# A change to a kernel

A Trainium2 kernel in Tile. Each change is traced through the code before it is run; then its result is given, and at the end why.

## The inputs

From the reference program:

~~~python
D_MODEL = 1024
BATCH = 1
SEQ = 256
DEPTH = 2
GLA_HEADS = 4
GLA_KEY = D_MODEL // 2
GLA_VAL = D_MODEL
GLA_DK = GLA_KEY // GLA_HEADS
GLA_DV = GLA_VAL // GLA_HEADS
GLA_GATE_RANK = 16
GLA_TAU = 16.0
GLA_CHUNK = 64
GLA_SPLITS = (GLA_KEY, GLA_KEY, GLA_VAL, GLA_VAL, GLA_GATE_RANK)
GLA_COLS = 2 * GLA_KEY + 2 * GLA_VAL + GLA_GATE_RANK
RWKV_DIM = D_MODEL // 2
RWKV_HEAD = 64
RWKV_HEADS = RWKV_DIM // RWKV_HEAD
RWKV_DECAY_RANK = 64
RWKV_A_RANK = 64
RWKV_G_RANK = 128
RWKV_SPLITS = (RWKV_DIM, RWKV_DECAY_RANK, RWKV_DIM, RWKV_DIM, RWKV_A_RANK, RWKV_G_RANK)
RWKV_COLS = 3 * RWKV_DIM + RWKV_DECAY_RANK + RWKV_A_RANK + RWKV_G_RANK
RWKV_LN_EPS = 64e-5
N_IN = GLA_COLS + RWKV_COLS + 2 * D_MODEL
FFN_DIM = ((8 * D_MODEL // 3 + 255) // 256) * 256
N_EXPERTS = 8
MOE_TOP_K = 2
MOE_FFN = 7 * D_MODEL // 2
N_DENSE = (DEPTH + 1) // 2
N_MOE = DEPTH // 2
NORM_EPS = 1e-6
kernel_name = 'hybrid_gla_rwkv7_moe_adaln'
~~~

The reference program's inputs, by name, type and shape:

~~~text
x: float32 [1, 256, 1024]
c: float32 [1, 1024]
w_ada: float32 [2, 1024, 6144]
b_ada: float32 [2, 6144]
ln1_g: float32 [2, 1024]
ln2_g: float32 [2, 1024]
w_in: float32 [2, 1024, 6928]
gla_alpha_up: float32 [2, 16, 512]
gla_alpha_b: float32 [2, 512]
gla_norm_g: float32 [2, 1024]
gla_w_o: float32 [2, 1024, 1024]
rwkv_mu: float32 [2, 1792]
rwkv_w0: float32 [2, 512]
rwkv_w2: float32 [2, 64, 512]
rwkv_a0: float32 [2, 512]
rwkv_a2: float32 [2, 64, 512]
rwkv_g2: float32 [2, 128, 512]
rwkv_k_k: float32 [2, 512]
rwkv_k_a: float32 [2, 512]
rwkv_r_k: float32 [2, 8, 64]
rwkv_lnx_g: float32 [2, 512]
rwkv_lnx_b: float32 [2, 512]
rwkv_w_o: float32 [2, 512, 1024]
w_out: float32 [2, 1024, 1024]
ffn_w1: float32 [1, 1024, 2816]
ffn_w3: float32 [1, 1024, 2816]
ffn_w2: float32 [1, 2816, 1024]
moe_router: float32 [1, 1024, 8]
moe_w1: float32 [1, 8, 1024, 3584]
moe_w3: float32 [1, 8, 1024, 3584]
moe_w2: float32 [1, 8, 3584, 1024]
lnf_g: float32 [1024]
~~~

## The kernel

This version passes the check below. Parts that the changes do not touch are left out, as marked.

~~~python
import math
from contextlib import ExitStack, nullcontext
import numpy as np
import concourse.bass as bass
import concourse.tile as tile
from concourse import mybir
F32 = mybir.dt.float32
F32R = mybir.dt.float32r
I32 = mybir.dt.int32
BF16 = mybir.dt.bfloat16
AF = mybir.ActivationFunctionType
ALU = mybir.AluOpType
AX = mybir.AxisListType
PSUM = bass.MemoryType.PSUM
P = 128
T = 256
D = 1024
KC = 8
L = 2
FFN = 2816
NF = FFN // P
MF = 3584
NJ = MF // 512
NE = 8
C_DECAY = 0.5 * math.exp(-0.5)
VEC = [("b_ada", 48), ("ln1", 8), ("ln2", 8), ("alpha_b", 4), ("norm_g", 8), ("mu", 14), ("w0", 4), ("a0", 4),
       ("k_k", 4), ("k_a", 4), ("r_k", 4), ("lnx_g", 4), ("lnx_b", 4)]
VOFF = {}
# ... lines 29 to 32 left out
NVEC = _o
XW = P + NE
CST = [("ident", 128), ("one", 1), ("blk", 128), ("amask", 128), ("iota", 128), ("rev", 8), ("trilx", 128)]
COFF = {}
# ... lines 37 to 40 left out
NCST = _o
NCST1 = COFF["trilx"][0]
GATE_SEQ = [("q", 0), ("k", 0), ("a", 0), ("a", 1), ("q", 1), ("k", 1), ("a", 2), ("a", 3), ("g", 0), ("g", 1),
            ("q", 2), ("k", 2), ("a", 4), ("a", 5), ("g", 2), ("g", 3), ("q", 3), ("k", 3), ("a", 6), ("a", 7),
            ("g", 4), ("g", 5), ("g", 6), ("g", 7)]
_A = [14 + n for n, (kind, _) in enumerate(GATE_SEQ) if kind == "a"]
PRE = [0, 1] + _A[:4]
NPRE = len(PRE)
def constants():
    c = np.zeros((P, NCST), np.float32)
    def put(n, a):
        c[:a.shape[0], COFF[n][0]:COFF[n][0] + a.shape[1]] = a
    i = np.arange(P)
    put("ident", np.eye(P))
    put("one", np.ones((P, 1)))
    put("blk", (i[:, None] // 64 == i[None, :] // 64).astype(np.float32))
    s, t = i[:, None] % 64, i[None, :] % 64
# ... lines 58 to 64 left out
def mtiles(w):
    k, m = w.shape[-2:]
    w = w.reshape(w.shape[:-2] + (k // P, P, m // P, P))
    n = w.ndim
    return np.transpose(w, tuple(range(n - 4)) + (n - 3, n - 2, n - 4, n - 1))
def cols(a):
    return np.swapaxes(a.reshape(a.shape[:-1] + (-1, P)), -1, -2)
def pack(inp):
# ... lines 73 to 93 left out
    t = np.stack([tl[n][:, :, i] for n, i in seq], 1)
    t = t.reshape(L, len(seq) // 2, 2, P, KC * P).transpose(0, 1, 3, 2, 4)
    o["win"] = np.ascontiguousarray(t).reshape(L, len(seq) // 2, P, 2048)
    w0 = np.stack([tl[n][0, :, i] for n, i in [seq[j] for j in PRE]], 2)
    o["win0"] = np.ascontiguousarray(w0.transpose(1, 0, 2, 3)).reshape(KC, P, NPRE * P)
# ... lines 99 to 104 left out
    o["alpha"] = f["gla_alpha_up"]
    def units(w, n):
        t = mtiles(w)
        l, _, m, k, _ = t.shape
        return np.ascontiguousarray(t.reshape(l, P, m // n, n, k * P).transpose(0, 2, 1, 3, 4)).reshape(
            l, m // n, P, n * k * P)
    o["wog"] = units(f["gla_w_o"], 2)
    o["wor"] = units(f["rwkv_w_o"], 4)
    o["wout"] = units(f["w_out"], 2)
    a, b = mtiles(f["ffn_w1"])[0], mtiles(f["ffn_w3"])[0]
    o["f13"] = np.ascontiguousarray(np.stack([a, b], 2).transpose(1, 0, 2, 3, 4)).reshape(NF, P, 2048)
# ... lines 116 to 124 left out
class K:
    def __init__(self, tc, A, ctx):
        self.tc, self.nc, self.A, self.ctx = tc, tc.nc, A, ctx
        self.cp = ctx.enter_context(tc.tile_pool(name="cp", bufs=1))
        self.ps = ctx.enter_context(tc.tile_pool(name="ps", bufs=1, space=PSUM))
        self.side = None
        self.late = []
        self.phase = 0
    def pj(self):
        return self.ps.tile([P, 512], F32, name="pj", bufs=3)
    def pc(self):
        return self.ps.tile([P, 512], F32, name="pc", bufs=2)
    def pg(self):
        return self.ps.tile([P, 512], F32, name="pg", bufs=2)
    def load_consts(self):
        nc, A, cp, st = self.nc, self.A, self.cp, self.st
        self.x = cp.tile([P, KC, T], F32, name="x")
        self.c = cp.tile([P, KC], F32, name="c")
        nc.sync.dma_start(self.c, A["cT"])
        nc.scalar.dma_start(self.x, A["xT"])
        self.vec = cp.tile([P, L, NVEC], F32, name="vec")
        nc.sync.dma_start(self.vec, A["vec"].rearrange("l p n -> p l n"))
        self.cst = cp.tile([P, NCST1], F32, name="cst")
        nc.scalar.dma_start(self.cst, A["cst"][:, :NCST1])
        self.bf = cp.tile([P, 2, P], BF16, name="bf")
        nc.gpsimd.memset(self.bf[:, 1], 1.0)
        self.router = cp.tile([P, KC * NE], F32, name="router")
        self.gmask = st.tile([P, P], I32, name="gmask")
        self.smask = st.tile([P, T], F32, name="smask")
        self.lnf = cp.tile([P, KC], F32, name="lnf")
        self.mod = [cp.tile([P, 48], F32, name=f"mod{l}") for l in range(L)]
        self.sbd = [st.tile([P, 4, P], F32, name=f"sbd{i}") for i in range(2)]
        for s in self.sbd:
            nc.gpsimd.memset(s, 0.0)
        self.att = st.tile([P, 2, P], F32, name="att0"), st.tile([P, 2, P], F32, name="att1")
        for a in self.att:
            nc.gpsimd.memset(a, 0.0)
        self.c32 = st.tile([P, KC, 32], F32, name="c32")
        sg = cp.tile([P, KC], F32, name="csg")
        nc.scalar.activation(sg, self.c, AF.Silu)
        nc.vector.tensor_copy(self.c32, sg[:, :, None].to_broadcast([P, KC, 32]))
    def load_late(self):
        nc, A = self.nc, self.A
        nc.scalar.dma_start(self.gmask, A["gmask"])
        nc.scalar.dma_start(self.smask, A["smask"])
        nc.scalar.dma_start(self.lnf, A["lnf"])
        nc.scalar.dma_start(self.router, A["router"])
        tri = self.cp.tile([P, P], F32, name="dg")
        nc.scalar.dma_start(tri, A["cst"][:, NCST1:])
        nc.vector.tensor_copy(self.bf[:, 0], tri)
    def k(self, n):
        a, b = COFF[n]
        return self.cst[:, a:b]
    def v(self, l, n, i=None):
        a, b = VOFF[n]
        if i is None:
            return self.vec[:, l, a:b]
        return self.vec[:, l, a + i:a + i + 1]
    def ahead(self):
        if self.todo:
            l, g, kc = self.todo.pop(0)
            w = self.st.tile([P, D], F32, name="araw", bufs=ARAW_BUFS)
            self.nc.sync.dma_start(w, self.A["wada"][l, kc * P:(kc + 1) * P, g * D:(g + 1) * D])
            self.units.append((l, g, kc, w))
    def pace(self, n):
        self.paced += n
        if self.paced >= PACE[self.phase]:
            self.paced -= PACE[self.phase]
            self.feed()
    def feed(self):
        nc = self.nc
        if self.late:
            self.late.pop(0)()
        if not self.units:
            self.ahead()
        if not self.units:
            return
        l, g, kc, w = self.units.pop(0)
        if kc == 0:
            self.acc = self.st.tile([P, D], F32, name="aacc", bufs=AACC_BUFS)
        acc = self.acc
        nc.gpsimd.tensor_tensor(w if kc else acc, w, self.c32[:, kc, 0:1].to_broadcast([P, D]), ALU.mult)
        if kc:
            nc.gpsimd.tensor_tensor(acc, acc, w, ALU.add)
        if kc == KC - 1:
            self.late = self.finish(l, g, acc)
        self.ahead()
    def finish(self, l, g, acc):
        nc = self.nc
        rows = []
        def sums():
            ps = self.ps.tile([P, 512], F32, name="ada")
            for j in range(4):
                nc.tensor.matmul(ps[32 * j:32 * j + 32, :T], self.k("one").to_broadcast([P, 32]),
                                 acc[:, j * T:(j + 1) * T], start=True, stop=True)
            rows.append(self.st.tile([P, T], F32, name="arows"))
            nc.scalar.activation(rows[0], ps[:, :T], AF.Copy)
        def turn():
            pt = self.ps.tile([P, 512], F32, name="ada")
            for b in range(2):
                nc.tensor.transpose(pt[:, b * P:(b + 1) * P], rows[0][:, b * P:(b + 1) * P], self.k("ident"))
            o = self.mod[l][:, g * 8:g * 8 + 8].rearrange("p (j b) -> p j b", j=4)
            a, _ = VOFF["b_ada"]
            nc.vector.tensor_tensor(
                o, pt[:, :T].rearrange("p (b j q) -> p j b q", b=2, j=4)[:, :, :, 0],
                self.vec[:, l, a + g * 8:a + g * 8 + 8].rearrange("p (j b) -> p j b", j=4), ALU.add)
            self.have = l * 6 + g
        return [sums, turn]
    def need(self, l, g):
        while self.have < l * 6 + g:
            if self.late:
                self.late.pop(0)()
            else:
                self.feed()
    def gain(self, l, which):
        self.need(l, 1 if which == 1 else 4)
        nc = self.nc
        A = self.cp.tile([P, KC], F32, name=f"gain{which}{l}")
        o = 8 if which == 1 else 32
        nc.vector.scalar_tensor_tensor(A, self.mod[l][:, o:o + 8], 1.0, self.v(l, f"ln{which}"), ALU.add, ALU.mult)
        sh = self.mod[l][:, 0:8] if which == 1 else self.mod[l][:, 24:32]
        return A, sh
    def stat_start(self):
        self.ss = self.pc()
    def stat(self, kc, pair=False, later=False):
        nc = self.nc
        sq = self.st.tile([P, T], F32, name="sq", bufs=2)
        nc.scalar.activation(sq, self.x[:, kc, :], AF.Square)
        if pair:
            if kc % 2 == 0:
                self.sq = sq
                return
            nc.vector.tensor_tensor(sq, sq, self.sq, ALU.add)
        def sums():
            for tt in range(2):
                nc.tensor.matmul(self.ss[:, tt:tt + 1], sq[:, tt * P:(tt + 1) * P], self.k("one"),
                                 start=kc < 2 - (not pair) and tt == 0, stop=kc == KC - 1, skip_group_check=True)
        if later:
            return sums
        sums()
    def rsq(self, src, n, scale=None, eps=None, floor=None):
        nc = self.nc
        w = self.cp.tile([P, 3, 16], F32, name="rsq", bufs=2)
        m, y, t = [w[:, i, :n] for i in range(3)]
        if floor is None:
            nc.vector.tensor_scalar(m, src, scale, eps, ALU.mult, ALU.add)
        else:
            nc.vector.tensor_scalar(m, src, floor, None, ALU.max)
        nc.vector.tensor_scalar(y.bitcast(I32), m.bitcast(I32), -0.5, float(0x5f200000), ALU.mult, ALU.add)
        for a, b in RSQ:
            nc.vector.tensor_tensor(t, y, y, ALU.mult)
            nc.vector.scalar_tensor_tensor(t, t, b, m, ALU.mult, ALU.mult)
            nc.vector.scalar_tensor_tensor(y, t, a, y, ALU.add, ALU.mult)
        return y
    def spread(self, out, cols):
        for tt in range(2):
            self.nc.tensor.matmul(out[:, tt * P:(tt + 1) * P], cols[tt], self.k("ident"), start=True, stop=True)
    def rstd(self):
        y = self.rsq(self.ss[:, :2], 2, 1.0 / D, 1e-6)
        rs = self.pc()[:, :T]
        self.spread(rs, [y[:, i:i + 1].to_broadcast([P, P]) for i in range(2)])
        return rs
    def split(self, src):
        nc = self.nc
        w = src.shape[-1]
        hi = self.st.tile([P, 512], F32R, name="hi", bufs=SPLIT_BUFS)
        lo = self.st.tile([P, 512], F32R, name="lo", bufs=SPLIT_BUFS)
        nc.scalar.activation(hi[:, :w], src, AF.Copy)
        nc.vector.tensor_tensor(lo[:, :w], src, hi[:, :w].bitcast(F32), ALU.subtract)
        return hi, lo
    def raw(self, ap, side=False):
        if side and self.side:
            w = self.side.tile([P, 2048], F32, name="raw2", bufs=4)
        else:
            w = self.st.tile([P, 2048], F32, name="raw", bufs=RAW_BUFS)
        if len(ap.shape) == 2:
            w = w[:, :ap.shape[1]]
        self.nc.sync.dma_start(w if len(ap.shape) == 2 else w.rearrange("p (a n) -> p a n", a=ap.shape[1]), ap)
        return w
    def project(self, w, act):
        nc = self.nc
        nk = w.shape[-1] // P
        self.pace(nk)
        o = self.pj()[:, :T]
        ah, al = act
        for g in range(0, nk, 4):
            hi, lo = self.split(w[:, g * P:(g + 4) * P])
            for i in range(4):
                kc = g + i
                s = slice(i * P, i * P + P)
                nc.tensor.matmul(o, hi[:, s], ah[:, kc, :], start=kc == 0, stop=False)
                nc.tensor.matmul(o, hi[:, s], al[:, kc, :], start=False, stop=False)
                nc.tensor.matmul(o, lo[:, s], ah[:, kc, :], start=False, stop=kc == nk - 1)
        return o
    def norm_split(self, kcs, gain, sh, rs, hh, hl, tmp):
        nc = self.nc
        for kc in kcs:
            t = tmp()
            nc.vector.scalar_tensor_tensor(t, self.x[:, kc, :], gain[:, kc:kc + 1], rs, ALU.mult, ALU.mult)
            nc.scalar.activation(hh[:, kc, :], t, AF.Identity, bias=sh[:, kc:kc + 1])
            nc.vector.scalar_tensor_tensor(hl[:, kc, :], t, sh[:, kc:kc + 1], hh[:, kc, :].bitcast(F32),
                                           ALU.add, ALU.subtract)
RSQ = ((1.68185903, -0.70388303), (1.5 + 4.755e-7, -0.5 - 1.585e-7))
RAW_BUFS = 3
HEAD = 2
WOUT = ((2, 'BT'), (3, 'TT'))
MOE_BUFS = 15
PLACES = [f"raw{i}" for i in range(6)] + ["acts", "late"] + [f"raw{i}" for i in range(6, MOE_BUFS)]
FIRST = ["acts", "late"] + [f"raw{i}" for i in (6, 7, 8, 4, 5, 12, 13, 14, 9, 10, 11, 2, 3, 1, 0)] + ["y"]
PACE = (18, 18, 18)
ARAW_BUFS = 2
AACC_BUFS = 2
SPLIT_BUFS = 5
R_BUFS = 6
G_BUFS = 9
SPLIT_MOE = 3
SUB = 1024
LOOK = 2
PRESPLIT = 3
DELAY = (2, 2, 4, 6, 6)
LAST = (1, 1, 2, 3, 3)
BACK = 6
SCATTER = (1, 2, 4, 5, 6, 7, 8, 9, 10, 11)
LOADS = {mybir.EngineType.SP}
ORDERED = {mybir.EngineType.PE, mybir.EngineType.DVE, mybir.EngineType.Activation}
def start(k, dp, hh, hl, tmp):
    nc, A = k.nc, k.A
    ps = k.rstd()
    rs = dp.tile([P, 512], F32, name="mis")[:, :T]
    nc.scalar.activation(rs, ps, AF.Copy)
    gain = k.cp.tile([P, KC], F32, name="gain10")
    ident, mod, b, ln = k.k("ident"), k.mod[0], k.v(0, "b_ada"), k.v(0, "ln1")
    slots = iter(("O", "UV", "BT", "TT", "AR", "BK", "vt"))
    acc = [k.pj() for _ in range(3)] + [k.pg() for _ in range(2)]
    wa, wi = {}, {}
    def load(a, i):
        if a == 0:
            w = dp.tile([P, 4096], F32, name="big")
            wa[a] = w[:, :2048], w[:, 2048:]
            for h in range(2):
                nc.sync.dma_start(wa[a][h], A["wad0"][a, h])
        elif a < 4:
            wa[a] = [k.raw(A["wad0"][a, h]) for h in range(2)]
        if i >= 0:
            for kc in (2 * i, 2 * i + 1):
                if kc < KC - 1:
                    wi[kc] = dp.tile([P, 2048], F32, name=next(slots))[:, :NPRE * P]
                    nc.sync.dma_start(wi[kc], A["win0"][kc])
                else:
                    wi[kc] = k.raw(A["win0"][kc])
    def scale(a):
        ps = k.ps.tile([P, 512], F32, name="ada")
        for h in range(2):
            for i in range(4):
                for j in range(4):
                    nc.tensor.matmul(ps[32 * j:32 * j + 32, :P], k.c32[:, 4 * h + i, :],
                                     wa[a][h][:, (4 * i + j) * P:(4 * i + j + 1) * P], start=h + i == 0,
                                     stop=h * i == 3)
        rows = k.st.tile([P, T], F32, name="arows")[:, :P]
        nc.scalar.activation(rows, ps[:, :P], AF.Copy)
        pt = k.ps.tile([P, 512], F32, name="ada")
        nc.tensor.transpose(pt[:, :P], rows, ident)
        for g in (1, 0):
            s = slice(8 * g + 2 * a, 8 * g + 2 * a + 2)
            nc.vector.tensor_tensor(mod[:, s], pt[:, 64 * g:64 * g + 64:32], b[:, s], ALU.add)
        s = slice(2 * a, 2 * a + 2)
        nc.vector.scalar_tensor_tensor(gain[:, s], mod[:, 8 + 2 * a:10 + 2 * a], 1.0, ln[:, s], ALU.add, ALU.mult)
        k.norm_split((2 * a, 2 * a + 1), gain, mod[:, 0:8], rs, hh, hl, tmp)
    def products(kc):
        for g in range(0, NPRE, 4):
            hi, lo = k.split(wi[kc][:, g * P:min(g + 4, NPRE) * P])
            for m in range(g, min(g + 4, NPRE)):
                o = acc[m // 2][:, m % 2 * T:m % 2 * T + T]
                q = slice((m - g) * P, (m - g + 1) * P)
                nc.tensor.matmul(o, hi[:, q], hh[:, kc, :], start=kc == 0 and m % 2 == 0, stop=False,
                                 skip_group_check=True)
                nc.tensor.matmul(o, hi[:, q], hl[:, kc, :], start=False, stop=False, skip_group_check=True)
                nc.tensor.matmul(o, lo[:, q], hh[:, kc, :], start=False, stop=kc == KC - 1, skip_group_check=True)
    load(0, -1)
    scale(0)
    for a in range(4):
# ... lines 406 to 409 left out
        products(2 * a + 1)
    return {i: acc[m // 2][:, m % 2 * T:m % 2 * T + T] for m, i in enumerate(PRE)}
def mixer(k, l):
    tc, nc, A = k.tc, k.nc, k.A
    ctx, loads = ExitStack(), ExitStack()
    dp = ctx.enter_context(tc.tile_pool(name=f"mix{l}", bufs=1, reuse_waits="tile"))
    loads.enter_context(tc.manual_schedule(engines=LOADS))
    def t1(w=T):
        return dp.tile([P, w], F32, name="t1" if w == T else f"t{w}", bufs=R_BUFS if w == T else 1)
    made = []
    def g1():
        return made.pop() if made else dp.tile([P, T], F32, name="g1", bufs=G_BUFS)
    V = lambda n, i: k.v(l, n, i)
    ident, blk = k.k("ident"), k.k("blk")
    sm = dp.tile([P, 1024], F32, name="sm")
    al = dp.tile([16, 512], F32, name="al")
    wpa = dp.tile([P, P], F32, name="wpa")
    dv = dp.tile([P, 26], F32, name="dv")
    hh = dp.tile([P, KC, T], F32R, name="hh")
    hl = dp.tile([P, KC, T], F32R, name="hl")
    pre = {} if l else start(k, dp, hh, hl, t1)
    W = {}
    def unit(u):
        if u not in W:
            W[u] = k.raw(A["win"][l, u])
        return W[u]
# ... lines 436 to 447 left out
    sgd = dp.tile([P, T], F32, name="sgd")
    pas = dp.tile([16, T], F32, name="pas")
    PC = dp.tile([P, 4, 4], F32, name="PC")
    O = dp.tile([P, 8, T], F32, name="O")
    big = dp.tile([P, 4096], F32, name="big")
    ff = dp.tile([P, 4, T], F32, name="ff")
    UV = dp.tile([P, 4, 8, 64], F32, name="UV")
    bv = dp.tile([P, 4, T], F32, name="bv")
    mis = dp.tile([P, 512], F32, name="mis")
    BT = dp.tile([P, 4, 512], F32, name="BT")
    TT = dp.tile([P, 32, 64], F32, name="TT")
    TW = dp.tile([P, 32, 32], F32, name="TW")
    zt = dp.tile([P, 240], F32, name="zt")
    AR = dp.tile([P, 4, 4, 2, 64], F32, name="AR")
# ... lines 462 to 465 left out
    ta = dp.tile([P, 8, T], F32, name="ta")
    gss = dp.tile([P, 8], F32, name="gss")
    made.append(g1())
    BK = dp.tile([P, 4, 4, 2, 64], F32, name="BK")
    vt = dp.tile([P, 2, 1024], F32, name="vt")
    act = (hh, hl)
    for i in [i for i in pre if i > 13]:
        nc.scalar.activation(ta[:, GATE_SEQ[i - 14][1]], pre.pop(i), AF.Tanh, scale=0.5)
    def tile_of(i):
        w = unit(i // 2)
        return w[:, (i % 2) * 1024:(i % 2) * 1024 + 1024]
    def proj(i):
        return pre.pop(i) if i in pre else k.project(tile_of(i), act)
    def shift(ps, i):
        o = t1()
        nc.scalar.activation(o, ps, AF.Identity, scale=omu[:, i:i + 1])
        nc.vector.scalar_tensor_tensor(o[:, 1:], ps[:, :T - 1], V("mu", i), o[:, 1:], ALU.mult, ALU.add)
        return o
    wdad = shift(proj(0), 12)
# ... lines 485 to 490 left out
    for kc in range(KC):
# ... lines 492 to 494 left out
        nc.tensor.matmul(pap[:16, :T], lo[:, s], hh[:, kc, :], start=False, stop=kc == KC - 1)
    nc.scalar.activation(pas, pap[:16, :T], AF.Copy)
    PP, IP, AI, KK = [big[:, i * 1024:(i + 1) * 1024].rearrange("p (h t) -> p h t", h=4) for i in range(4)]
    for hp in range(2):
# ... lines 499 to 521 left out
    ch = lambda a: a.rearrange("p (c t) -> p c t", c=4)
    def head_sums(ps, ht, sq):
        for tt in range(2):
            nc.tensor.matmul(ps[:, tt * 8 + 2 * ht:tt * 8 + 2 * ht + 2], sq[:, tt * P:(tt + 1) * P], blk[:, ::64],
                             start=ht == 0 and tt == 0, stop=ht == 3, skip_group_check=True)
    def head_cols(y, to):
        nc.scalar.activation(to.rearrange("p (i n) -> p i n", n=64), y[:, :, None].to_broadcast([P, 16, 64]), AF.Copy)
        return lambda ht: [to[:, (tt * 8 + 2 * ht) * 64:(tt * 8 + 2 * ht + 2) * 64] for tt in range(2)]
    pss = k.pc()
    def turned(vs, ht):
        pv = k.pc()
        for c in range(4):
            nc.tensor.transpose(pv[0:64, c * P:(c + 1) * P], vs[:, c * 64:(c + 1) * 64], ident)
        nc.scalar.activation(UV[0:64, :, 2 * ht:2 * ht + 2, :].rearrange("p c h v -> p c (h v)"),
                             pv[0:64].rearrange("p (c n) -> p c n", c=4), AF.Copy)
    vs = None
    for ht in range(4):
# ... lines 539 to 571 left out
    AT = dp.tile([P, 32, P], F32, name="big")
    am = k.k("amask")[:, None, :].to_broadcast([P, 4, P])
    for ht in range(4):
        for par in range(2):
# ... lines 576 to 580 left out
            nc.vector.tensor_tensor(AT[:, 2 * ht + par:32:8, :], pa_.rearrange("p (c n) -> p c n", c=4), am, ALU.mult)
        pt = k.pc()
        for c in range(4):
            nc.tensor.transpose(pt[:, c * P:(c + 1) * P], BK[:, ht, c].rearrange("p a t -> p (a t)"), ident)
        nc.scalar.activation(BT[:, :, ht * P:(ht + 1) * P], pt.rearrange("p (c n) -> p c n", c=4), AF.Copy)
    Z = dp.tile([P, 32, 32], F32, name="ff")
    nc.gpsimd.memset(TT[96:128, :, 0:32], 0.0)
    for q in range(2):
        s = slice(64 + 32 * q, 96 + 32 * q)
        nc.vector.transpose(Z[s], AT[s, :, 32 * q:32 * q + 32].rearrange("p m t -> p t m"))
    for s in range(1, 31):
        n = 31 - s
        zz = zt[64:128, :n * s].rearrange("p (t j) -> p t j", j=s)
        nc.vector.tensor_tensor(zz, Z[64:128, s + 1:, s:s + 1].to_broadcast([64, n, s]),
                                Z[64:128, s:s + 1, 0:s].to_broadcast([64, n, s]), ALU.mult)
        nc.vector.tensor_tensor(Z[64:128, s + 1:, 0:s], Z[64:128, s + 1:, 0:s], zz, ALU.add)
    nc.vector.memset(Z[64:128].rearrange("p t s -> p (t s)")[:, ::33], 1.0)
# ... lines 598 to 600 left out
    for half in range(2):
# ... lines 602 to 606 left out
        nc.scalar.activation(TW[96:128, half * 16:half * 16 + 16, :],
                             pw[96:128].rearrange("p (m s) -> p m s", m=16), AF.Copy)
    for half in range(2):
        pw = k.pc()
# ... lines 611 to 614 left out
        nc.scalar.activation(TT[64:96, half * 16:half * 16 + 16, 32:64],
                             pw[64:96].rearrange("p (m s) -> p m s", m=16), AF.Copy)
    Y = dp.tile([P, 4, T], F32, name="TW")
    PCb = lambda p, c: PC[64 * p:64 * p + 64, :, c:c + 1].to_broadcast([64, 4, 64])
    for c in range(4):
        S, Sn = k.sbd[c % 2], k.sbd[(c + 1) % 2]
# ... lines 621 to 625 left out
        for h in range(8):
            nc.tensor.matmul(px[64:128, h * 64:h * 64 + 64], AT[0:64, c * 8 + h, 0:64], UV[0:64, c, h, :],
                             start=c == 0 and h == 0, stop=True, skip_group_check=True)
        xs = mis
        nc.scalar.activation(xs[64:128], px[64:128], AF.Copy)
        pu = k.pc()
        for h in range(8):
# ... lines 633 to 635 left out
        if c < 3:
# ... lines 637 to 642 left out
            for p in range(2):
# ... lines 644 to 646 left out
                if c:
                    nc.vector.tensor_tensor(o, blkp, S[s, :, 64 * p:64 * p + 64], ALU.add)
                    nc.vector.tensor_tensor(o, o, PCb(p, c), ALU.mult)
                else:
                    nc.vector.tensor_tensor(o, blkp, PCb(p, c), ALU.mult)
        py = k.pc()
# ... lines 653 to 656 left out
        for h in range(8):
            ht, p = h // 2, h % 2
            nc.tensor.matmul(py[64 * p:64 * p + 64, ht * 64:ht * 64 + 64], UV[:, c, h, :], AT[:, c * 8 + h, 64:128],
                             start=c == 0 and ht == 0, stop=True, skip_group_check=True)
        nc.scalar.activation(Y[:, :, c * 64:c * 64 + 64], py[:, :T].rearrange("p (h t) -> p h t", h=4), AF.Copy)
    yhl = dp.tile([P, 8, T], F32R, name="AR")
    yh, yl = yhl[:, 0:4], yhl[:, 4:8]
# ... lines 664 to 673 left out
    for ht in range(4):
# ... lines 675 to 680 left out
        nc.vector.tensor_tensor(u, u, pg[:, :T], ALU.mult)
        nc.scalar.activation(yh[:, ht], u, AF.Copy)
        nc.vector.tensor_tensor(yl[:, ht], u, yh[:, ht].bitcast(F32), ALU.subtract)
    def values(half):
# ... lines 685 to 696 left out
        for tt in range(2):
            nc.scalar.activation(vt[:, tt, half * 512:half * 512 + 512], pv[tt], AF.Copy)
    def decays():
        e, zb = O[:, 0:4], O[:, 4:8]
# ... lines 701 to 715 left out
    def decay(h):
        eb, enb = g1(), g1()
        nc.scalar.activation(eb, lb[:, h], AF.Exp, scale=1.0 / 16)
        nc.scalar.activation(enb, lb[:, h], AF.Exp, scale=-1.0 / 16)
        return eb, enb
    def head(qp, eb):
        qe = g1()
        nc.vector.scalar_tensor_tensor(qe, qp, float(128 ** -0.5), eb, ALU.mult, ALU.mult)
        return qe
    def head2(h, kp, qe, eb, enb):
        ke = g1()
        nc.vector.tensor_tensor(ke, kp, enb, ALU.mult)
        kd = g1()
        nc.vector.tensor_tensor(ch(kd), ch(ke), ch(eb)[:, :, 63:64].to_broadcast([P, 4, 64]), ALU.mult)
        yield
        att = k.att[h % 2]
        pa_ = k.pg()
        for p in range(2):
            q = slice(p * P, p * P + P)
            nc.tensor.matmul(pa_[:, q], ke[:, q], qe[:, q], start=True, stop=True)
        nc.vector.copy_predicated(att, k.gmask[:, None, :].to_broadcast([P, 2, P]),
                                  pa_[:, :T].rearrange("p (a n) -> p a n", a=2))
        pt = k.pg()
        for p in range(2):
            q = slice(p * P, p * P + P)
            nc.tensor.transpose(pt[:, q], kd[:, q], ident)
        kdt = g1()
        nc.scalar.activation(kdt, pt[:, :T], AF.Copy)
        yield
        pk = [k.pg(), k.pg()]
# ... lines 746 to 749 left out
        Ss = [g1()]
        nc.scalar.activation(Ss[0], pk[0][:, :T], AF.Copy)
        for c, o in ((1, pk[1][:, :T]), (2, pk[0][:, T:])):
            S = g1()
# ... lines 754 to 757 left out
        for d in range(2):
            vs = slice(h * T + d * P, h * T + d * P + P)
            for p in range(2):
                nc.tensor.matmul(po[:, d * T + p * P:d * T + p * P + P], vt[:, p, vs], att[:, p, :],
                                 start=d == 0 and p == 0, stop=False, skip_group_check=True)
            for c in range(1, 4):
                nc.tensor.matmul(po[:, d * T + c * 64:d * T + c * 64 + 64], Ss[c - 1][:, d * P:(d + 1) * P],
                                 qe[:, c * 64:c * 64 + 64], start=False, stop=True, skip_group_check=True)
        po3 = po.rearrange("p (d t) -> p d t", d=2)
        nc.scalar.activation(O[:, 2 * h:2 * h + 2], po3, AF.Copy)
        pq = k.pg()
        sq = g1(), g1()
# ... lines 770 to 773 left out
        for tt in range(2):
            nc.tensor.matmul(pq[:, tt:tt + 1], sq[0][:, tt * P:(tt + 1) * P], k.k("one"), start=tt == 0, stop=True,
                             skip_group_check=True)
        nc.vector.tensor_copy(gss[:, 2 * h:2 * h + 2], pq[:, :2])
    def gate(i, pg):
        u = g1()
        nc.scalar.activation(u, pg, AF.Tanh, scale=0.5)
        nc.vector.scalar_tensor_tensor(u, u, 1.0, pg, ALU.add, ALU.mult)
        nc.vector.tensor_tensor(O[:, i], u, O[:, i], ALU.mult)
# ... lines 783 to 786 left out
    for n, (kind, i) in enumerate(GATE_SEQ):
        if (kind, i) == ("q", 2):
            values(1)
        if kind == "a" and not l and 14 + n in PRE:
            continue
        ps = proj(14 + n)
        for g in list(heads.values()):
            next(g, None)
        if kind == "q":
            qes[i] = head(ps, ebs[i][0])
        elif kind == "k":
            heads[i] = head2(i, ps, qes[i], *ebs[i])
            next(heads[i])
            if i < 3:
                ebs[i + 1] = decay(i + 1)
        elif kind == "a":
            nc.scalar.activation(ta[:, i], ps, AF.Tanh, scale=0.5)
        else:
            for _ in heads.pop(i // 2, ()):
                pass
            gate(i, ps)
    oh = dp.tile([P, 8, T], F32R, name="BK")
    ol = dp.tile([P, 8, T], F32R, name="vt")
    gsr = k.rsq(gss, 8, 1.0 / 256, 1e-5)
    for h in range(4):
        pb = k.pg()
        k.spread(pb, [gsr[:, 2 * h + tt:2 * h + tt + 1].to_broadcast([P, P]) for tt in range(2)])
        for d in range(2):
            i = 2 * h + d
            u = g1()
            nc.vector.scalar_tensor_tensor(u, O[:, i], V("norm_g", i), pb[:, :T], ALU.mult, ALU.mult)
            nc.scalar.activation(oh[:, i], u, AF.Copy, scale=0.5)
            nc.vector.scalar_tensor_tensor(ol[:, i], u, 0.5, oh[:, i].bitcast(F32), ALU.mult, ALU.subtract)
    for i in range(8):
        if i % 2 == 0:
            w = k.raw(A["wog"][l, i // 2])
        py = k.project(w[:, (i % 2) * 1024:(i % 2) * 1024 + 1024], (oh, ol))
        nc.vector.scalar_tensor_tensor(ta[:, i], ta[:, i], 1.0, py, ALU.add, ALU.mult)
    mh = dp.tile([P, 8, T], F32R, name="BK")
    ml = dp.tile([P, 8, T], F32R, name="vt")
    late = {}
    for u, n in WOUT:
        late[u] = dp.tile([P, 2048], F32, name=n)
        nc.sync.dma_start(late[u], A["wout"][l, u])
    for i in range(8):
        gb = k.project(tile_of(38 + i), act)
# ... lines 833 to 836 left out
        py = k.project(w[:, (i % 4) * 512:(i % 4) * 512 + 512], (yh, yl))
        nc.vector.scalar_tensor_tensor(tb, tb, 1.0, py, ALU.add, ALU.mult)
        nc.vector.tensor_tensor(tb, tb, ta[:, i], ALU.add)
        nc.scalar.activation(mh[:, i], tb, AF.Copy, scale=0.5)
        nc.vector.scalar_tensor_tensor(ml[:, i], tb, 0.5, mh[:, i].bitcast(F32), ALU.mult, ALU.subtract)
    if l == 0:
# ... lines 843 to 845 left out
    for i in range(8):
        if i % 2 == 0:
            w = late[i // 2] if i // 2 in late else k.raw(A["wout"][l, i // 2])
            k.need(l, 2)
            if i == 0 and l:
                tail = early(k, l)
        po = k.project(w[:, (i % 2) * 1024:(i % 2) * 1024 + 1024], (mh, ml))
        nc.vector.scalar_tensor_tensor(k.x[:, i], po, k.mod[l][:, 16 + i:17 + i], k.x[:, i], ALU.mult, ALU.add)
        if i == 0 and not l:
            k.stat_start()
        for f in pend:
            f()
        pend = [f for f in (k.stat(i, i < 6, True), l and (lambda i=i: tail(i))) if f]
    with tc.manual_schedule(engines={mybir.EngineType.PE}) if l else nullcontext():
        for f in pend:
            f()
    ctx.close()
def ffn(k, l):
    tc, nc, A = k.tc, k.nc, k.A
    with tc.tile_pool(name="ffn", bufs=1, reuse_waits="tile") as dp:
        k.side = dp
        t1 = lambda: dp.tile([P, T], F32, name="t1", bufs=6)
        hh = dp.tile([P, KC, T], F32R, name="hh")
        hl = dp.tile([P, KC, T], F32R, name="hl")
        gain, sh = k.gain(l, 2)
        rs = k.rstd()
        k.norm_split(range(KC), gain, sh, rs, hh, hl, t1)
        acc = [k.pc(), k.pg(), k.pc(), k.pg()]
        pend = []
        def second(f, a, w2):
            ah, al = a
            for m in range(8):
                if m % 4 == 0:
                    hi, lo = k.split(w2[:, m * P:(m + 4) * P])
                o = acc[m // 2][:, (m % 2) * T:(m % 2) * T + T]
                s = slice((m % 4) * P, (m % 4) * P + P)
                nc.tensor.matmul(o, hi[:, s], ah, start=f == 0 and m % 2 == 0, stop=False, skip_group_check=True)
                nc.tensor.matmul(o, hi[:, s], al, start=False, stop=False, skip_group_check=True)
                nc.tensor.matmul(o, lo[:, s], ah, start=False, stop=f == NF - 1, skip_group_check=True)
        for f in range(NF):
# ... lines 886 to 893 left out
            ah = dp.tile([P, T], F32R, name="ah", bufs=3)
            al = dp.tile([P, T], F32R, name="al", bufs=3)
            nc.scalar.activation(ah, u, AF.Copy)
            nc.vector.tensor_tensor(al, u, ah.bitcast(F32), ALU.subtract)
            if pend:
                second(*pend.pop())
            k.pace(8)
            pend.append((f, (ah, al), w2[:, (f % 2) * 1024:(f % 2) * 1024 + 1024]))
        second(*pend.pop())
        for m in range(8):
            o = acc[m // 2][:, (m % 2) * T:(m % 2) * T + T]
            nc.vector.scalar_tensor_tensor(k.x[:, m], o, k.mod[l][:, 40 + m:41 + m], k.x[:, m], ALU.mult, ALU.add)
        k.stat_start()
# ... lines 907 to 909 left out
def moe(k, l, out):
    tc, nc, A = k.tc, k.nc, k.A
    ctx = ExitStack()
    dp = ctx.enter_context(tc.tile_pool(name="moe", bufs=1, reuse_waits="tile"))
    sp = ctx.enter_context(tc.tile_pool(name="moew", bufs=1, reuse_waits="tile"))
    ident = k.k("ident")
    th = dp.tile([P, 2, D], F32R, name="th")
    tl = dp.tile([P, 2, D], F32R, name="tl")
    order = []
    for e in range(NE):
        for j in range(NJ):
            order += [(e, j, 0), (e, j, 1)]
            if e or j:
                order.append((e, j - 1, 2) if j else (e - 1, NJ - 1, 2))
    order.append((NE - 1, NJ - 1, 2))
    order = [o + (h,) for o in order for h in range(2)]
    todo, blocks = list(order), []
    once = {n: sp.tile([P, 2048], F32, name=n) for n in PLACES}
    once["y"] = dp.tile([P, 2048], F32, name="y")
    slots = list(FIRST)
    def fetch(most=MOE_BUFS):
        while todo and len(blocks) < most:
            n = slots.pop(0)
            w = once.pop(n) if n in once else sp.tile([P, 2048], F32, name=n)
            e, j, b, h = todo[0]
            nc.sync.dma_start(w, A["moe"][e, j, b][:, h * 2048:(h + 1) * 2048])
            blocks.append((w, todo.pop(0)))
            if n[:3] == "raw":
                slots.append(n)
    def split(eng=nc.vector):
        w, at = blocks[0]
        q = len(part)
        s = slice(q * SUB, (q + 1) * SUB)
        hi, lo = [sp.tile([P, SUB], F32R, name=n, bufs=SPLIT_MOE) for n in ("hi", "lo")]
        nc.scalar.activation(hi, w[:, s], AF.Copy)
        eng.tensor_tensor(lo, w[:, s], hi.bitcast(F32), ALU.subtract)
        ready.append((hi, lo, at + (q,)))
        part.append(q)
        if len(part) == 2048 // SUB:
            part.clear()
            blocks.pop(0)
            fetch()
    held = {}
    def parts(n, kind=F32):
        if n not in held:
            held[n] = sp.tile([P, 4, 512], kind, name=n)
        return held[n]
    turns = [0, 0]
    def room():
        turns[0] += 1
        return parts("late")[:, turns[0] % 3]
    part = []
    ready = []
    fetch(len(FIRST))
    iota, rev = k.k("iota"), k.k("rev")
    R = dp.tile([P, 10, 2, NE], F32, name="R")
    sc = dp.tile([P, 6, 2, 1], F32, name="sc")
    lg, comb, posm, tmp = R[:, 7], R[:, 6], R[:, 8], R[:, 9]
    mask = dp.tile([P, 2, NE], BF16, name="mask")
    cnt = dp.tile([P, 1], F32, name="cnt")
    cnti = dp.tile([P, 1], I32, name="cnti")
    oh = []
    def choose():
# ... lines 973 to 978 left out
        for i in range(2):
# ... lines 980 to 983 left out
            nc.vector.tensor_reduce(cm, cand, AX.X, ALU.max)
            nc.vector.tensor_tensor(o, cand, cm.to_broadcast([P, 2, NE]), ALU.is_equal)
            oh.append(o)
            if i == 0:
# ... lines 988 to 992 left out
    def place():
        pp = k.pj()
        tri, one = k.bf[:, 0], k.bf[:, 1]
        nc.tensor.matmul(pp[:, 0:NE], tri, mask[:, 0], start=True, stop=True)
        nc.tensor.matmul(pp[:, NE:2 * NE], tri, mask[:, 1], start=True, stop=False)
        nc.tensor.matmul(pp[:, NE:2 * NE], one, mask[:, 0], start=False, stop=True)
        nc.tensor.matmul(pp[:, 2 * NE:3 * NE], one, mask[:, 0], start=True, stop=False)
        nc.tensor.matmul(pp[:, 2 * NE:3 * NE], one, mask[:, 1], start=False, stop=True)
        nc.vector.tensor_scalar(posm, mask, -1e4, 1e4, ALU.mult, ALU.add)
        return pp
    def rows_of(c, y, lo=False):
        n = 3 if c < 2 else 2
        s = slice(c * 384, c * 384 + n * P)
        for tt in range(2):
            x = k.xT[tt][c][:, :n * XW].rearrange("p (i c) -> p i c", i=n)[:, :, :P]
            h, l = [t[:, tt, s].rearrange("p (i c) -> p i c", i=n) for t in (th, tl)]
            if not lo:
                nc.scalar.activation(h, x, AF.Copy, scale=y[:, tt:tt + 1])
            else:
                nc.vector.scalar_tensor_tensor(l, x, y[:, tt:tt + 1], h.bitcast(F32), ALU.mult, ALU.subtract)
    def weigh(pp):
        e2, den = sc[:, 2], sc[:, 3]
        nc.vector.tensor_tensor(e2, sc[:, 1], sc[:, 0], ALU.subtract)
        nc.scalar.activation(e2, e2, AF.Exp)
        nc.vector.tensor_reduce(cnt, pp[:, 2 * NE:3 * NE], AX.X, ALU.max)
        nc.vector.tensor_copy(cnti, cnt)
        nc.vector.tensor_scalar(den, e2, 1.0, None, ALU.add)
        nc.vector.reciprocal(den, den)
        nc.vector.tensor_tensor(e2, e2, den, ALU.mult)
        nc.vector.tensor_tensor(comb, oh[0], den.to_broadcast([P, 2, NE]), ALU.mult)
        nc.vector.tensor_tensor(tmp, oh[1], e2.to_broadcast([P, 2, NE]), ALU.mult)
        nc.vector.tensor_tensor(comb, comb, tmp, ALU.add)
    def experts(base):
        if base:
            io = parts("late")[:, 3, :P]
            nc.vector.tensor_scalar(io, iota, float(base), None, ALU.add)
        else:
            io = iota
        clock, tasks = [0], []
        def after(ticks, f):
            tasks.append((clock[0] + ticks, f))
            tasks.sort(key=lambda t: t[0])
        def tick():
            clock[0] += 1
            while tasks and tasks[0][0] <= clock[0]:
                tasks.pop(0)[1]()
        def slots_of(pair):
            Pm = dp.tile([P, 2, 2, P], F32R, name="Pm", bufs=2)
            for i in range(2):
                for tt in range(2):
                    nc.vector.tensor_scalar(Pm[:, tt, i], io, posm[:, tt, 2 * pair + i:2 * pair + i + 1], None,
                                            ALU.is_equal)
            gs = dp.tile([P, 2], F32, name="gs", bufs=2)
            return Pm, gs, []
        def back(pair, Pm, gs, PT):
# ... lines 1048 to 1054 left out
            PT.append(dp.tile([P, 512], F32R, name="PT", bufs=2))
            pt = k.pg()
            for i in range(2):
                for tt in range(2):
                    nc.tensor.transpose(pt[:, (2 * i + tt) * P:(2 * i + tt + 1) * P], Pm[:, tt, i].bitcast(F32), ident)
            nc.scalar.activation(PT[0], pt, AF.Copy)
        def gather(Pm, kc, xh, xl, bank=k.pg):
            pg = bank()[:, :T]
            sh = k.sh[:, kc:kc + 1]
            for z, src in enumerate((th, tl)):
                for tt in range(2):
                    nc.tensor.matmul(pg, src[:, tt, kc * P:(kc + 1) * P], Pm[:, tt].rearrange("p a b -> p (a b)"),
                                     start=z + tt == 0, stop=z * tt == 1)
            nc.scalar.activation(xh[:, kc], pg, AF.Identity, bias=sh)
            nc.vector.scalar_tensor_tensor(xl[:, kc], pg, sh, xh[:, kc].bitcast(F32), ALU.add, ALU.subtract)
        if base:
            blocks.clear()
            todo[:] = order
            fetch()
        def pieces(e, j, b):
            for h in range(2):
                for q in range(2048 // SUB):
                    while blocks and len(ready) <= LOOK:
                        split()
                    hi, lo, at = ready.pop(0)
                    assert at == (e, j, b, h, q)
                    yield (h * 2048 + q * SUB) // 512, hi, lo
                    tick()
        def up(e, j, b, p):
            q = slice(e % 2 * P, e % 2 * P + P)
            for o, hi, lo in pieces(e, j, b):
                for z in range(SUB // 512):
                    kc = o + z
                    s = slice(z * 512, z * 512 + 512)
                    nc.tensor.matmul(p, xh[:, kc, q], hi[:, s], start=kc == 0, stop=False)
                    nc.tensor.matmul(p, xl[:, kc, q], hi[:, s], start=False, stop=False)
                    nc.tensor.matmul(p, xh[:, kc, q], lo[:, s], start=False, stop=kc == KC - 1)
        def down(e, j, py, act):
            ah, al = act
            if j == 0:
                py += [k.pc(), k.pc()]
            for o, hi, lo in pieces(e, j, 2):
                for n in range(2):
                    for z in range(SUB // 1024):
                        c = o // 2 + z
                        s = slice(z * 1024 + n * 512, z * 1024 + n * 512 + 512)
                        nc.tensor.matmul(py[n], ah[:, c], hi[:, s], start=j == 0 and c == 0, stop=False)
                        nc.tensor.matmul(py[n], al[:, c], hi[:, s], start=False, stop=False)
                        nc.tensor.matmul(py[n], ah[:, c], lo[:, s], start=False, stop=j == NJ - 1 and c == 3)
        def hidden(ph):
# ... lines 1105 to 1108 left out
            def gate():
                nc.scalar.activation(u, ph[0], AF.Silu)
            def product():
                nc.vector.tensor_tensor(u, u, ph[1], ALU.mult)
            def turn():
                pt.append(k.pg())
                for z in range(4):
                    nc.tensor.transpose(pt[0][:, z * P:(z + 1) * P], u[:, z * P:(z + 1) * P], ident)
            def high():
                nc.scalar.activation(ah, pt[0], AF.Copy)
            def rest():
                nc.vector.tensor_tensor(al, pt[0], ah.bitcast(F32), ALU.subtract)
            pt = []
            return act, (gate, product, turn, high, rest)
        def scatter(py, gate, PT, i, bank=k.pg):
            y2 = dp.tile([P, 2, D], F32R, name="y")
            yh, yl = y2[:, 0], y2[:, 1]
            PTe = PT[0][:, i * T:(i + 1) * T]
            pds = {}
            def rows(n):
                s = slice(n * 512, n * 512 + 512)
                nc.scalar.activation(yh[:, s], py[n], AF.Identity, scale=gate)
                nc.vector.scalar_tensor_tensor(yl[:, s], py[n], gate, yh[:, s].bitcast(F32), ALU.mult, ALU.subtract)
            def product(m):
                pd = pds[m] = bank()
                for z in range(2):
                    s = slice((m + z) * P, (m + z + 1) * P)
                    nc.tensor.matmul(pd[:, z * T:(z + 1) * T], yh[:, s], PTe, start=True, stop=False)
                    nc.tensor.matmul(pd[:, z * T:(z + 1) * T], yl[:, s], PTe, start=False, stop=True)
            def add(m):
                pd = pds.pop(m)
                for z in range(2):
                    nc.vector.scalar_tensor_tensor(k.x[:, m + z], pd[:, z * T:(z + 1) * T],
                                                   k.mod[l][:, 40 + m + z:41 + m + z], k.x[:, m + z], ALU.mult, ALU.add)
# ... lines 1143 to 1146 left out
        def gains():
            names = [slots.pop(0) for _ in range(2)]
            dg, o = [sp.tile([P, 2048], F32, name=n) for n in names]
            slots.extend(names)
            for kc in range(KC):
                nc.gpsimd.tensor_tensor(dg[:, kc * P:(kc + 1) * P], ident, k.lnf[:, kc:kc + 1].to_broadcast([P, P]),
                                        ALU.mult)
            return dg, o
        def finish(steps, dg, o):
            k.stat_start()
            sqs, xT = {}, {}
            def square(m, n=1):
                sqs[m] = room()
                nc.scalar.activation(sqs[m][:, :n * T], k.x[:, m:m + n].rearrange("p a t -> p (a t)"), AF.Square)
                if n == 2:
                    nc.gpsimd.tensor_tensor(sqs[m][:, :T], sqs[m][:, :T], sqs[m][:, T:], ALU.add)
            def stat(m):
                for tt in range(2):
                    nc.tensor.matmul(k.ss[:, tt:tt + 1], sqs[m][:, tt * P:(tt + 1) * P], k.k("one"),
                                     start=m + tt == 0, stop=m == KC - 1, skip_group_check=True)
            def turn(m):
                for tt in range(2):
                    if m % 4 == 0:
                        xT[m // 4, tt] = next(banks)()
                    nc.tensor.matmul(xT[m // 4, tt][:, m % 4 * P:(m % 4 + 1) * P], k.x[:, m, tt * P:(tt + 1) * P],
                                     dg[:, m * P:(m + 1) * P], start=True, stop=True)
            r0, r1, p0, a0, p2, a2, p4, a4, p6, a6 = steps
            for f in (r0, r1, p0, p2, p4, p6, a0):
                f()
            banks = iter((lambda: k.ps.tile([P, 512], F32, name="ada"), k.pj, k.pg, k.pg))
            square(0, 2)
            turn(0)
            turn(1)
            a2()
            square(2, 2)
            turn(2)
            turn(3)
            stat(0)
            a4()
            square(4, 2)
            turn(4)
            stat(2)
            a6()
            square(6)
            square(7)
            stat(4)
            stat(6)
            stat(7)
            turn(5)
            turn(6)
            turn(7)
            y = k.rsq(k.ss[:, :2], 2, 1.0 / D, 1e-6)
            for (h, tt), b in sorted(xT.items()):
                s = slice(tt * D + h * 512, tt * D + h * 512 + 512)
                if tt:
                    nc.vector.tensor_scalar(o[:, s], b, y[:, tt:tt + 1], None, ALU.mult)
                else:
                    nc.scalar.activation(o[:, s], b, AF.Copy, scale=y[:, tt:tt + 1])
                (nc.scalar if h and not tt else nc.sync).dma_start(out[tt, :, h * 512:(h + 1) * 512], o[:, s])
        pend = None
        with tc.manual_schedule(engines=ORDERED):
            nxt = [dp.tile([P, KC, T], F32R, name=n) for n in ("xh", "xl")]
# ... lines 1209 to 1229 left out
            for e in range(NE):
# ... lines 1231 to 1233 left out
                for j in range(NJ):
# ... lines 1235 to 1245 left out
                    if i == 1 and e < NE - 1:
# ... lines 1247 to 1249 left out
                        if j == NJ - 1:
                            nxt = [dp.tile([P, KC, T], F32R, name=n) for n in ("xh", "xl")]
# ... lines 1252 to 1272 left out
def early(k, l):
# ... lines 1274 to 1277 left out
    pr = k.cp.tile([P, KC, NE], F32, name="wg")
    k.lgs = k.cp.tile([P, NE], F32, name="lgs")
    k.part = k.cp.tile([P, 2, NE], F32, name="part")
# ... lines 1281 to 1283 left out
    nc.tensor.matmul(pb[:, :KC * NE], k.k("one").to_broadcast([P, P]), pr.rearrange("p k e -> p (k e)"), start=True,
                     stop=True)
    nc.vector.tensor_reduce(k.lgs, pb[:, :KC * NE].rearrange("p (k e) -> p e k", k=KC), AX.X, ALU.add)
    k.xT = [[k.pg(), k.pc(), k.ps.tile([P, 512], F32, name="ada")], [k.pg(), k.pc(), k.pj()]]
    k.ss = k.xT[0][2][:, 400:402]
    def tile_(kc):
        dg = k.cp.tile([P, XW], F32, name="dg")
# ... lines 1291 to 1293 left out
        for tt in range(2):
# ... lines 1295 to 1300 left out
            elif kc == 5:
                t = k.cp.tile([P, NE], F32, name="lgt", bufs=2)
# ... lines 1303 to 1306 left out
    def logit(tt, b, n):
        return k.xT[tt][b][:, :n * XW].rearrange("p (i c) -> p c i", i=n)[:, P:]
    return tile_
def program(tc, A, dbg=None):
    ctx = ExitStack()
    with ctx:
        k = K(tc, A, ctx)
        nc = k.nc
        def dump(n):
            if dbg and n in dbg:
                nc.sync.dma_start(A[n], k.x)
            return dbg and dbg[-1] == n
        with tc.tile_pool(name="st", bufs=1) as k.st:
# ... lines 1320 to 1340 left out
def kernel(**inputs):
# ... lines 1342 to 1345 left out
    A = {}
    for n, a in arrays.items():
        A[n] = nc.dram_tensor(n, a.shape, mybir.dt.from_np(a.dtype), kind="ExternalInput").ap()
    A["out"] = nc.dram_tensor("out", (2, P, D), F32, kind="ExternalOutput").ap()
# ... lines 1350 to 1354 left out
~~~

## The check

Each version is built for the chip and then run in the instruction-level simulator with its race detector on. The run must end, and the outputs must be finite and agree with the reference within bounds. A version can fail by a data race, a semaphore race, a deadlock, NaN or inf, wrong values, a read of memory that it has not written, or a refusal by the build. The simulator fills memory that was never written with NaN and refuses most reads of bytes that still belong to an earlier tile. Tile gives a tile its slot at its first write; tiles of one tag take their slots in the order in which the code first writes them, while other ready work may be reordered; a deadlock over slots is found when the kernel is built. The race detector takes semaphore waits and drains, with what follows from them, as order. Queue order serves between TensorE's matmuls and transposes, except in the row-tile case below; on another engine it does not order a compute instruction's write after an earlier compute instruction's read, whatever the distance. It also counts as data races, when nothing orders them, two engines on one PSUM bank and 32-partition quadrant, reads included; two matmuls from different row tiles of one tiling mode into one bank and quadrant; and two Pool instructions in which different Q7 cores both read or both write the same 16 partitions, the cores being counted from each operand's start partition. A wait on an engine's compute instruction covers its earlier compute instructions. Most reads of SBUF or PSUM bytes last written under another tensor's name are refused, padding included.

## Change 1, to the kernel above

~~~diff
--- before.py
+++ after.py
@@ -181,7 +181,7 @@
             return self.vec[:, l, a:b]
         return self.vec[:, l, a + i:a + i + 1]
     def ahead(self):
-        if self.todo:
+        while self.todo and len(self.units) < ARAW_BUFS:
             l, g, kc = self.todo.pop(0)
             w = self.st.tile([P, D], F32, name="araw", bufs=ARAW_BUFS)
             self.nc.sync.dma_start(w, self.A["wada"][l, kc * P:(kc + 1) * P, g * D:(g + 1) * D])
@@ -201,24 +201,19 @@
             return
         l, g, kc, w = self.units.pop(0)
         if kc == 0:
-            self.acc = self.st.tile([P, D], F32, name="aacc", bufs=AACC_BUFS)
-        acc = self.acc
-        nc.gpsimd.tensor_tensor(w if kc else acc, w, self.c32[:, kc, 0:1].to_broadcast([P, D]), ALU.mult)
-        if kc:
-            nc.gpsimd.tensor_tensor(acc, acc, w, ALU.add)
+            self.acc = self.ps.tile([P, 512], F32, name="ada")
+        for j in range(4):
+            nc.tensor.matmul(self.acc[32 * j:32 * j + 32, :T], self.c32[:, kc, :], w[:, j * T:(j + 1) * T],
+                             start=kc == 0, stop=kc == KC - 1)
         if kc == KC - 1:
-            self.late = self.finish(l, g, acc)
+            self.late = self.finish(l, g, self.acc)
         self.ahead()
     def finish(self, l, g, acc):
         nc = self.nc
         rows = []
-        def sums():
-            ps = self.ps.tile([P, 512], F32, name="ada")
-            for j in range(4):
-                nc.tensor.matmul(ps[32 * j:32 * j + 32, :T], self.k("one").to_broadcast([P, 32]),
-                                 acc[:, j * T:(j + 1) * T], start=True, stop=True)
+        def copy():
             rows.append(self.st.tile([P, T], F32, name="arows"))
-            nc.scalar.activation(rows[0], ps[:, :T], AF.Copy)
+            nc.scalar.activation(rows[0], acc[:, :T], AF.Copy)
         def turn():
             pt = self.ps.tile([P, 512], F32, name="ada")
             for b in range(2):
@@ -229,7 +224,7 @@
                 o, pt[:, :T].rearrange("p (b j q) -> p j b q", b=2, j=4)[:, :, :, 0],
                 self.vec[:, l, a + g * 8:a + g * 8 + 8].rearrange("p (j b) -> p j b", j=4), ALU.add)
             self.have = l * 6 + g
-        return [sums, turn]
+        return [copy, turn]
     def need(self, l, g):
         while self.have < l * 6 + g:
             if self.late:
@@ -331,9 +326,8 @@
 MOE_BUFS = 15
 PLACES = [f"raw{i}" for i in range(6)] + ["acts", "late"] + [f"raw{i}" for i in range(6, MOE_BUFS)]
 FIRST = ["acts", "late"] + [f"raw{i}" for i in (6, 7, 8, 4, 5, 12, 13, 14, 9, 10, 11, 2, 3, 1, 0)] + ["y"]
-PACE = (18, 18, 18)
-ARAW_BUFS = 2
-AACC_BUFS = 2
+PACE = (12, 22, 18)
+ARAW_BUFS = 4
 SPLIT_BUFS = 5
 R_BUFS = 6
 G_BUFS = 9
~~~

### Trace

1. The diff, hunk by hunk.
 - `ahead`: `if self.todo` becomes `while self.todo and len(self.units) < ARAW_BUFS`. It touches tag "araw" in `st` and the SP loads from `wada`.
 - `feed`: the GpSimd multiply and add into "aacc" (SBUF) go. In their place come four matmuls per unit into a PSUM tile of tag "ada", accumulating over kc = 0..7.
 - `finish`: `sums` becomes `copy`, which only reads `acc[:, :T]` into "arows". `turn` is unchanged and still takes an "ada" tile. The returned list is `[copy, turn]`.
 - Constants: PACE (18,18,18) becomes (12,22,18), ARAW_BUFS 2 becomes 4, and AACC_BUFS is removed.

2. Space. Each "araw" or "aacc" tile is 1024 × 4 = 4096 bytes per partition. Before: 2 + 2 tiles, 16384 bytes. After: 4 tiles, 16384 bytes. There is no growth. In PSUM, `ps` holds pj 3, pc 2, pg 2 and "ada" 1 (the pool's `bufs=1`), which makes eight 2 KiB banks, all of them. "ada" therefore has exactly one slot.

3. Does the `while` overrun the "araw" slots? With four units queued, `units.pop(0)` leaves three, the matmuls reading `w` are written, and `self.ahead()` then adds one. The fifth tile's DMA takes the slot of the popped `w`, whose four readers precede it in code. The wait is on matmuls already written, so this rotation by itself is sound. The initial filling of `todo` lies in `program`, partly left out.

4. Are the matmuls legal? The stationary operand is `self.c32[:, kc, :]`, [128, 32], written by the `tensor_copy` in `load_consts`. The moving operand is `w[:, j*T:(j+1)*T]`, [128, 256] in F32. The output is partitions 32j..32j+31, 256 columns, 1024 bytes within one bank. Contraction runs over 128 partitions, so the four j differ in column tile only, not in row tile. `scale` in `start` uses the same operand shapes.

5. Are the partial sums kept? At kc = 0, each j sets `start`. The Trainium skill's page on PSUM says that this clears the bits over the bank on the quadrants written, and quadrant j is written by j alone. kc = 1..7 then add on set bits. Other matmuls come between units, but they go to other banks so long as the slot stays with `acc`. The value computed is the sum over kc and partitions of c times w, repeated on 32 rows, which is what `turn` expects when it takes `[:, :, :, 0]`. The arithmetic closes.

6. How long does `acc` hold the "ada" slot? It is first written at kc = 0 and last read by `copy`. Formerly `sums` wrote and evacuated its "ada" tile inside one call, so the hold was short. Now it covers eight feeds plus the `copy`. The question is whether another "ada" tile is first written inside that span.

7. The feeds by hand, in mixer 0. Call the groups G0 and G1, and count feeds from kc = 0 of G0.
 - Feed 1: `acc(G0)` takes "ada".
 - Feeds 2 to 7: kc = 1..6 accumulate.
 - Feed 8: kc = 7, and `self.late = [copy0, turn0]`.
 - Feed 9: `self.late.pop(0)()` runs `copy0`, writing arows(G0) and reading `acc(G0)`. The same feed then pops kc = 0 of G1, creates `acc(G1)` and writes it. The "ada" slot passes to `acc(G1)` after `copy0`.
 - Feed 10: `self.late.pop(0)()` runs `turn0`, whose `pt` is a new "ada" tile, first written by the transposes of arows(G0). Then kc = 1 of G1 goes into `acc(G1)`.
 So in code order `pt(G0)` follows `acc(G1)` on a one-slot tag, while `acc(G1)` still has seven units and its `copy1` to come.

8. Can reordering save it? The transposes of `turn0` wait for the slot, and the matmuls kc = 1..7 of G1 do not depend on them, so those might be moved ahead. `acc(G1)` is then complete and needs only `copy1`. `copy1` writes `self.st.tile([P, T], F32, name="arows")`, in pool `st` with `bufs=1`: one slot. That slot belongs to arows(G0) until its last reader, the transposes of `turn0`, has run. The cycle is: `turn0` waits for "ada" from `acc(G1)`; `acc(G1)` is released by `copy1`; `copy1` waits for "arows" from arows(G0); arows(G0) is released by `turn0`. No order of the other work breaks it. If the matmuls stay in code order behind `turn0`, the hold is even more direct.

9. Does `need` break up the pattern? Inside `need`, `if self.late: self.late.pop(0)()` drains `copy` and `turn` back to back before another feed, so a group finished there is safe. It must fall between feed 8 and feed 9, however. In mixer 0 the first printed `need` after `start` is `k.need(l, 2)` in the wout loop. Before it come 20 gate projections of 8 (160), eight wog of 8 (64), eight of `tile_of(38 + i)` (64) and eight wor of 4 (32), 320 in all, apart from left-out ones. At 12 per feed that is at least 26 feeds; even at 22 it is 14. Feeds 9 and 10 thus come from `pace`, with no `need` between. `start` does not use `project`, and covers groups 0 and 1 of layer 0; later needs for groups 2 and 4, and layer 1's mod, show that several groups remain.

10. Remaining places. The "ada" tiles in `scale` close before the mixer's projections in code. `early` and the final `finish` also take "ada"; parts of `early` are left out, and its fate is not needed for the finding. `AACC_BUFS` has no other printed use. The removed GpSimd work took its waits along; `w` is now guarded by its DMA and its matmul readers only.

11. Forecast. Accumulation flags, operands and space hold. The one fault is the cycle between the single "ada" slot and the single "arows" slot, first met when `turn` of one group follows kc = 0 of the next. It depends on the order of the printed code and not on timing, so it should be met on every schedule, as a slot deadlock found when the kernel is built.

Verdict before the run: it deadlocks (chance of passing: 3 in 100).

### Result

The version deadlocked.

~~~text
DeadlockException: Deadlock detected!
Tile ada_1906 (needed by I-1907, InstMatmult from kernel.py::220) is waiting for a slot of tag 'ada' (without tag= or offset=, a tile's tag is its name) of pool 'ps' (bufs=1); all of that tag's slots are held by ada_1857.
Tile arows_2380 (needed by I-2381, InstActivation from kernel.py::216) is waiting for a slot of tag 'arows' (without tag= or offset=, a tile's tag is its name) of pool 'st' (bufs=1); all of that tag's slots are held by arows_1855.
Tile araw_2387 (needed by I-2388, InstDMACopy from kernel.py::187) is waiting for a slot of tag 'araw' (without tag= or offset=, a tile's tag is its name) of pool 'st' (bufs=4); all of that tag's slots are held by araw_2101, araw_2161, araw_2286, araw_2334.
If the tiles on a line above must be live at the same time, raise bufs= for their tag or give some of them another tag.
  line 1344, in kernel: with tile.TileContext(nc) as tc:
~~~

## Trying a fix

Steps 7 and 8 found this: `ada_1857` is the next group's `acc`, `ada_1906` is `pt`, and `arows_2380` waits behind `arows_1855`. The four `araw` tiles queue behind it. `turn` must precede the next `acc`. `early` also holds "ada", so groups must close before it.

~~~diff
--- before.py
+++ after.py
@@ -194,5 +194,5 @@
     def feed(self):
         nc = self.nc
-        if self.late:
+        while self.late:
             self.late.pop(0)()
         if not self.units:
@@ -843,4 +843,5 @@
             k.need(l, 2)
             if i == 0 and l:
+                k.need(l, 5)
                 tail = early(k, l)
         po = k.project(w[:, (i % 2) * 1024:(i % 2) * 1024 + 1024], (mh, ml))
~~~

Each feed now runs `copy` and `turn` before a new `acc`, so the slot passes from `acc` to `pt` to the next `acc`, each released by work already written. `need(l, 5)` closes the last group before `early` takes "ada", and does nothing if that is already so. Space is unchanged: eight PSUM banks, four "araw" tiles. The left-out filling of `todo` and other left-out "ada" users remain the risk, a modest one. Chance of passing: 83 in 100.

The patched version passed the check.

The run confirms the patched version, which was not run on a chip. For the check it cures the fault, giving up `copy` and `turn` in separate feeds. Neither hunk ran alone; "groups must close before it" guesses at left-out lines, where `early` may already call `need`, so `k.need(l, 5)` is not proven necessary. "The four `araw` tiles queue behind it" is false: they hold the slots, and a fifth tile, `araw_2387`, waits.

## Why change 1 failed

The rule is the message's: a tile waits for a slot of its tag, and here what would release each slot waits for the other slot. In the first kernel the sum was in SBUF "aacc", and `sums` wrote and copied its "ada" tile in one call, so no "ada" tile of these lines stayed open from one feed to the next.

On a chip. The build stops while the instructions are being ordered, so no program exists and nothing reaches a chip.

The trace in hindsight. Step 8 decided it: the loop over "ada" and "arows" is the one that the message names.

Step 4 is false in "uses the same operand shapes": in `scale` the moving operand is `wa[a][h][:, (4 * i + j) * P:(4 * i + j + 1) * P]`, [128, 128], into `:P`; only the stationary [128, 32] agrees. The finding does not rest on it.

The counts of step 9 hold: 160 + 64 + 64 + 32 = 320, at least 26 feeds at 12 and 14 at 22. That no `need` falls between rests partly on left-out lines; the deadlock bears it out. The doubt in step 8 whether the later matmuls overtake `turn` is likely settled too: the four "araw" tiles still held are all numbered after `turn`'s waiting tile, so earlier ones were freed.

Step 10 set `early` aside. The patched version closes all groups before it, a precaution whose need the run does not show.

To carry over. When a tile stays open across several calls, list the other tiles of its tag that the code first writes before its release. If they need more slots than are free, follow what the release needs, other tags with no free slot included.
